# A change to a kernel

A Trainium2 kernel in raw Bass. Each change is traced through the code before it is run; then its result is given, and at the end why.

## The inputs

From the reference program:

~~~python
D_MODEL = 1024
BATCH = 1
SEQ = 512
DEPTH = 1
DEC_BATCH = 8
DEC_SEQ = 8
PAST_LEN = 2048
PAGE_SIZE = 128
HEAD_DIM = 64
MIX_WIDTH = D_MODEL
A_WIDTH = MIX_WIDTH // 2
B_WIDTH = MIX_WIDTH - A_WIDTH
A_HEADS = A_WIDTH // HEAD_DIM
B_HEADS = B_WIDTH // (2 * HEAD_DIM)
B_VDIM = 2 * HEAD_DIM
DILATIONS = ((128, 1), (512, 4), (2048, 16))
WINDOW_MAX = 2048
BAND_BLOCK = 128
D_FF = ((8 * D_MODEL // 3 + 127) // 128) * 128
ROPE_THETA = 10000.0
LN_EPS = 1e-5
RMS_EPS = 1e-5
DEEPNORM_ALPHA = (2.0 * DEPTH) ** 0.25
DEEPNORM_BETA = (8.0 * DEPTH) ** -0.25
FFN_RES = 0.5
N_ADA = 9
QKV_SPLITS = (A_WIDTH, 2 * A_WIDTH, 3 * A_WIDTH,
              3 * A_WIDTH + 2 * B_HEADS * HEAD_DIM,
              3 * A_WIDTH + 4 * B_HEADS * HEAD_DIM)
QKV_WIDTH = 3 * A_WIDTH + 4 * B_HEADS * HEAD_DIM + B_HEADS * B_VDIM
kernel_name = "hybrid_dilated_diff_attn_decoder_step"
_drawn_inputs = setup_inputs
def setup_inputs(seed: int = 0) -> dict:
    key = jax.random.key(seed)
    ks = jax.random.split(key, 24)
    f32 = jnp.float32
    n_pages = PAST_LEN // PAGE_SIZE
    n_pool = (DEC_BATCH * n_pages * 5) // 4
    w_buf = min(WINDOW_MAX, PAST_LEN)
    def nrm(k, shape, scale=1.0):
        return jax.random.normal(k, shape, f32) * scale
    perm = jax.random.permutation(ks[8], n_pool)
    page_table = perm[: DEC_BATCH * n_pages].reshape(DEC_BATCH, n_pages).astype(jnp.int32)
    return {
        "x_prompt": nrm(ks[0], (BATCH, SEQ, D_MODEL)),
        "x_sample": nrm(ks[1], (DEC_BATCH, DEC_SEQ, D_MODEL)),
        "c_prompt": nrm(ks[2], (BATCH, D_MODEL)),
        "c_sample": nrm(ks[3], (DEC_BATCH, D_MODEL)),
        "cache_win_k": nrm(ks[4], (DEPTH, DEC_BATCH, w_buf, A_HEADS, HEAD_DIM)),
        "cache_win_v": nrm(ks[5], (DEPTH, DEC_BATCH, w_buf, A_HEADS, HEAD_DIM)),
        "cache_diff_k": nrm(ks[6], (DEPTH, n_pool, PAGE_SIZE, B_HEADS, 2, HEAD_DIM)),
        "cache_diff_v": nrm(ks[7], (DEPTH, n_pool, PAGE_SIZE, B_HEADS, B_VDIM)),
        "page_table": page_table,
        "ln_g": 1.0 + nrm(ks[9], (DEPTH, 3, D_MODEL), 0.02),
        "ln_b": nrm(ks[10], (DEPTH, 3, D_MODEL), 0.02),
        "w_ada": nrm(ks[11], (DEPTH, D_MODEL, N_ADA * D_MODEL), D_MODEL ** -0.5),
        "b_ada": nrm(ks[12], (DEPTH, N_ADA * D_MODEL), 0.02),
        "ffn1_w_in": nrm(ks[13], (DEPTH, D_MODEL, 2 * D_FF), D_MODEL ** -0.5),
        "ffn1_w_out": nrm(ks[14], (DEPTH, D_FF, D_MODEL), DEEPNORM_BETA * D_FF ** -0.5),
        "ffn2_w_in": nrm(ks[15], (DEPTH, D_MODEL, 2 * D_FF), D_MODEL ** -0.5),
        "ffn2_w_out": nrm(ks[16], (DEPTH, D_FF, D_MODEL), DEEPNORM_BETA * D_FF ** -0.5),
        "w_qkv": nrm(ks[17], (DEPTH, D_MODEL, QKV_WIDTH), D_MODEL ** -0.5),
        "w_o": nrm(ks[18], (DEPTH, MIX_WIDTH, D_MODEL), DEEPNORM_BETA * MIX_WIDTH ** -0.5),
        "diff_lambda": nrm(ks[19], (DEPTH, 4, HEAD_DIM), 0.1),
        "subln_g": 1.0 + nrm(ks[20], (DEPTH, B_VDIM), 0.02),
    }
def setup_inputs(seed=0):
    import zlib
    import numpy as np
    out = dict(_drawn_inputs(seed))
    spreads = {}
    factors = {'diff_lambda': 3.619, 'subln_g': 29.619, 'cache_win_k': 3.828, 'cache_win_v': 3.541}
    for name, (base, spread) in spreads.items():
        noise = np.random.default_rng([zlib.crc32(name.encode()), seed]).standard_normal(out[name].shape)
        drawn = base * np.exp(spread * noise) if base else spread * noise
        out[name] = __import__('jax').numpy.asarray(drawn.astype(out[name].dtype))
    for name, factor in factors.items():
        out[name] = (out[name] * factor).astype(out[name].dtype)
    return out
~~~

## The kernel

This version passes the check below. Parts that the changes do not touch are left out, as marked.

~~~python
import math
from contextlib import ExitStack
import concourse.bass as bass
import numpy as np
from concourse import mybir
F32 = mybir.dt.float32
F32R = mybir.dt.float32r
I32 = mybir.dt.int32
ALU = mybir.AluOpType
ACT = mybir.ActivationFunctionType
AX_X = mybir.AxisListType.X
ds = bass.ds
P = 128
D = 1024
DB = D // P
NPR = 512
PT_ = NPR // P
NB = 8
NS = 8
NSM = NB * NS
T = NPR + NSM
# ... lines 22 to 26 left out
NC_ = 1 + NB
# ... lines 28 to 30 left out
QW = 512
E = 64
PAST = 2048
PAGE = 128
NPAGE = PAST // PAGE
# ... lines 36 to 40 left out
MASKED = -1e30
WCH = HB * P
# ... lines 43 to 48 left out
A_TILES = A_EVERY + A_REST
A_KEYS = A_TILES * P
A_CHUNKS = (3, 3, 2, 2)
B_CHUNKS = (4, 4, 4, 4)
KV_TILES = A_TILES + NPAGE
RING = KV_TILES // 2
NEWW = 2 * NSM - NS
def constants():
# ... lines 57 to 64 left out
    def log_count(delta):
# ... lines 66 to 68 left out
        return np.where(n > 0, np.log(np.maximum(n, 1)), MASKED).astype(np.float32)
    row, col = np.arange(P)[:, None], np.arange(NPR)[None, :]
    delta = row + (NPR - P) - col
    causal = np.where(delta >= 0, 0.0, MASKED).astype(np.float32)
    every = (np.arange(A_EVERY)[:, None] + STEP * np.arange(P)[None, :]).ravel()
    g, q = np.divmod(np.arange(P), REST_Q)
    rest = (PAST - DENSE + A_EVERY + np.arange(A_REST)[:, None] + (STEP * g + A_REST * q)[None, :]).ravel()
# ... lines 76 to 85 stand in the diff
    }
def build(nc, x_prompt, x_sample, c_prompt, c_sample, win_k, win_v, diff_k, diff_v, page_table, ln_g, ln_b,
          w_ada, b_ada, f1_in, f1_out, f2_in, f2_out, w_qkv, w_o, diff_lambda, subln_g,
          ident_d, rope_d, mask_a_d, mask_b_d, past_a_d, new_ab_d,
          y_prompt, y_sample, wkp, wvp, wks, wvs, dkp, dvp, dks, dvs):
    with ExitStack() as ctx:
        sems = {}
        def sem(name):
            if name not in sems:
                sems[name] = ctx.enter_context(nc.semaphore(name))
            return sems[name]
        at = [nc.sbuf_base + (-nc.sbuf_base) % 64]
        def place(name, shape, dt=F32, offset=None):
            size = int(np.prod(shape[1:])) * 4
            where = at[0] if offset is None else offset
            if offset is None:
                at[0] += (size + 63) // 64 * 64
            assert where + size <= nc.sbuf_usable_end, name
            return nc.alloc_sbuf_tensor_at(name, shape, dt, offset=where), where + (size + 63) // 64 * 64
        ident, _ = place("ident", [P, P])
# ... lines 106 to 109 left out
        stat, _ = place("stat", [P, 64])
# ... lines 111 to 121 left out
        wlo, treg = place("wlo", [P, 2, WCH], F32R)
# ... lines 123 to 145 left out
        QT, o = place("QT", [P, 8, T], offset=freg)
        KT, o = place("KT", [P, 8, T], offset=o)
        V, o = place("V", [P, 2, PT_ + 1, QW], offset=o)
        PTo = o
# ... lines 150 to 169 stand in the diff
        VH0, o = place("VH0", [P, PT_, P], offset=o)
        PP, o = place("PP", [P, 4, NPR], offset=o)
        QP, o = place("QP", [P, 2, 2, P], offset=o)
# ... lines 173 to 176 left out
        assert o <= treg
# ... lines 178 to 208 left out
        ps = ctx.enter_context(nc.psum_tensor("ps", [P, 8, 512], F32))
        block = ctx.enter_context(nc.Block())
        def pairs(eng, n, body, tail=0, head=1):
# ... lines 212 to 270 left out
        def fuse_affine(st):
            eng = nc.gpsimd
            a, b = modT[:, 3 * st + 1, :, :], modT[:, 3 * st, :, :]
            wide = lambda c: colT[:, c + (st - 1) * DB:c + st * DB].unsqueeze(2).to_broadcast([P, DB, NC_])
# ... lines 275 to 353 left out
        def first_pool():
            eng = nc.gpsimd
            eng.wait_ge(sem("cols"), 2)
            for half in range(2):
# ... lines 358 to 361 left out
                wide = lambda i: modT[:, i, ds_, 1:NC_].unsqueeze(3).to_broadcast([P, 4, NB, NS])
# ... lines 363 to 365 left out
        def modulate_vector(st):
# ... lines 367 to 369 left out
            for d in range(DB):
# ... lines 371 to 380 left out
                if d == 3:
                    eng.wait_ge(sem("step_shi"), st + 2)
                    upper, low = sample_parts(st)
# ... lines 384 to 486 left out
        def quarters_pool():
            eng = nc.gpsimd
            eng.wait_ge(sem("ada_used"), 2 * NM)
            split = lambda ap: ap.rearrange("p d (b s) -> p d b s", s=NS)
            for k in range(2):
                rows_ = slice(4 * k, 4 * k + 4)
                wide = lambda i: modT[:, i, rows_, 1:NC_].unsqueeze(3).to_broadcast([P, 4, NB, NS])
# ... lines 494 to 508 left out
        def modulate_pool_sums():
# ... lines 510 to 512 left out
            split = lambda ap: ap.rearrange("p d (b s) -> p d b s", s=NS)
            wide = lambda i: modT[:, i, :, 1:NC_].unsqueeze(3).to_broadcast([P, DB, NB, NS])
# ... lines 515 to 529 left out
        def modulate_pool(st):
# ... lines 531 to 534 left out
            wide = lambda i: modT[:, i, :, 1:NC_].unsqueeze(3).to_broadcast([P, DB, NB, NS])
# ... lines 536 to 546 left out
        def project_tensor(st, ph, xhi, xlo):
# ... lines 548 to 555 left out
            def variance(d):
                pe.wait_ge(sem("step_sq"), st * DB + d + 1)
                for j in range(4):
                    r, c = quarter(j)
                    m = pe.matmul(ps[r, 5, 0:TQ], one_d[:, 0:32], squares(st)[:, d, c], start=(d == 0), stop=(d == DB - 1),
                                  tile_position=(0, 32 * j))
                m.then_inc(sem("step_var"), 1)
            def mean_quarters(x, first):
                for j in range(4):
                    r, c = quarter(j)
                    m = pe.matmul(ps[r, 4, 0:TQ], one_d[:, 0:32], x[:, c], start=first, stop=not first,
                                  tile_position=(0, 32 * j), skip_group_check=True)
# ... lines 568 to 830 left out
        A11, S2, S3, S1, A12, S4, A22 = range(7)
# ... lines 832 to 1279 left out
        def first_products(i, half):
# ... lines 1281 to 1284 left out
            for k in range(DB):
                for j in range(4):
                    m = pe.matmul(ps[32 * j:32 * j + 32, 4 + i, half * P:(half + 1) * P], cT[:, k, :],
                                  w[:, k, j * P:(j + 1) * P], start=(k == 0), stop=(k == DB - 1),
                                  tile_position=(0, 32 * j))
# ... lines 1290 to 1320 left out
        def ada_products(i, kh):
# ... lines 1322 to 1326 left out
            for k in range(4 * kh, 4 * kh + 4):
                for j in range(4):
                    m = pe.matmul(ps[32 * j:32 * j + 32, 4 + i % 2, 0:256], cT[:, k, :],
                                  wada[n % 4][:, k % 4, j * 256:(j + 1) * 256], start=(k == 0), stop=(k == DB - 1),
                                  tile_position=(0, 32 * j))
# ... lines 1332 to 1563 left out
        def qkv_tensor():
# ... lines 1565 to 1567 left out
            for g in range(6):
                for c in range(4):
                    if 4 * g + c >= BY_SLICE:
# ... lines 1571 to 1574 left out
                        for t in range(PT_ + 1):
                            if c == 0 and 5 * g + t >= 6:
                                g0, t0 = divmod(5 * g + t - 6, 5)
# ... lines 1578 to 1626 left out
        def qkv_vector():
            eng = nc.vector
            both = tmp[0:NSM, 3, 0:QW]
# ... lines 1630 to 1637 left out
            def rotate(g, t):
# ... lines 1639 to 1643 left out
                if t == PT_:
                    add_samples(g, both).then_inc(sem("both"), 1)
                    eng.wait_ge(sem("both"), ROTS.index(g) + 1)
# ... lines 1647 to 1661 left out
                eng.tensor_tensor(o[:, :, 1, :], q(0)[:, :, 1, :], q(1)[:, :, 0, :], ALU.add).then_inc(sem("rot"), 1)
# ... lines 1663 to 1674 left out
            sample_v(5)
        QUARTERS = 8
        LAG = 5
# ... lines 1678 to 1687 stand in the diff
            return 16 * (b * (DMAS[0][c] + DMAS[1][c]) + DMAS[0][c] + m * DMAS[1][c])
        def first_tile(i):
            return sum(CH[k // 4][k % 4] for k in range(i))
        def ring_tile(i, k):
            return (first_tile(i) + k) % RING
        def freed_quarters(b, i):
# ... lines 1694 to 1696 left out
            run, tile = divmod(old, KV_TILES)
            return QUARTERS * run + max(k for k in range(QUARTERS) if first_tile(k) <= tile) + 1
        def positive(n):
            return not isinstance(n, int) or n > 0
        def back(b, i, lag):
            return (b, i - lag) if i >= lag else (b - 1, i - lag + QUARTERS)
        def alive(b):
            return not isinstance(b, int) or 0 <= b < NB
        def mixer_of(b, run):
            return run if not isinstance(b, int) else int(b >= 4)
# ... lines 1707 to 1720 left out
        def turn_of(pm, b, i):
            return QUARTERS * b + i if pm == 0 else 16 + 4 * b + i // 2
# ... lines 1723 to 1736 left out
        LAST = NB - 1
        VALUES_LAST = 1
        def attend_loads():
# ... lines 1740 to 1745 left out
            def load(b, i, is_v):
# ... lines 1747 to 1756 left out
                if last:
                    eng.wait_ge(sem("d_kt"), 4 * (QUARTERS * LAST + 6))
                    eng.wait_ge(sem("v_landed3"), landed_at(LAST, 0, 3))
                elif free and is_v:
                    eng.wait_ge(sem("d_pv"), free)
# ... lines 1762 to 1765 left out
                if m == 0:
                    r0 = ring_tile(i, 0)
# ... lines 1768 to 1771 left out
                    eng.dma_start(ring[:, r0:r0 + n, :], src).then_inc(s, 16)
# ... lines 1773 to 1778 left out
        def attend_sync(load):
            eng = nc.sync
            def body(b, run):
                for i in quarters(b):
# ... lines 1783 to 1785 left out
                    if b == NB and vi > 5:
                        vi = 13 - vi
                    if alive(vb) and (vb, vi) not in ((0, 0), (0, 1), (0, 2), (0, 3)):
                        load(vb, vi, 1)
            each_sequence(body)
        def attend_pool():
            eng = nc.gpsimd
            eng.memset(stat[:, 6:7], 0.0).then_inc(sem("d_zero"), 1)
# ... lines 1794 to 1800 stand in the diff
                for i in quarters(b):
                    if not alive(b):
                        continue
                    m, c = divmod(i, 4)
                    n = QUARTERS * b + i
                    if c == 0:
                        if positive(n - 4):
# ... lines 1808 to 1816 stand in the diff
                            eng.wait_ge(sem("p_score"), n - 2)
                        for h in range(2):
                            r = slice(h * E, (h + 1) * E)
                            eng.tensor_copy(QP[r, h, q % 2, :],
                                            QT[r, ds(b, 1), q * P:(q + 1) * P].rearrange("p a t -> p (a t)")).then_inc(sem("p_query"), 1)
                        eng.wait_ge(sem("p_query"), n + 2)
                    if pm == 1 and i == 6 or pm == 0 and i in (2, 6):
                        hd = head_of(pm, b, i)
                        if positive(heads_before(pm, b)):
# ... lines 1826 to 1835 left out
        def attend_tensor():
# ... lines 1837 to 1839 left out
            def turn_keys(b, i, f):
                m, c = divmod(i, 4)
                nt, kw = CH[m][c], P
# ... lines 1843 to 1845 left out
                if positive(2 * q + f // 2):
                    pe.wait_ge(sem("d_kcv" if f % 2 else "d_kca"), 2 * q + f // 2)
                for k in range(nt):
                    mm = pe.transpose(ps[:, f % 2, k * kw:(k + 1) * kw], k_ring[:, ring_tile(i, k), f * P:(f + 1) * P], ident[0:kw, 0:kw])
                mm.then_inc(sem("d_kt"), 1)
            def scores(b, i):
                m, c = divmod(i, 4)
# ... lines 1853 to 1890 stand in the diff
                mm.then_inc(sem("d_pt"), 1)
            def tile_of(b, i, k):
                if isinstance(b, int) and (b, i) == (LAST, 7):
                    return k_ring[:, VALUES_LAST + k, :]
                return v_ring[:, ring_tile(i, k), :]
            def values(b, i):
# ... lines 1897 to 1915 stand in the diff
            def prompt_scores(b, i):
                q = i // 2
                n, w = QUARTERS * b + i, (q + 1) * P
                pe.wait_ge(sem("p_query"), n + 2)
                if positive(n):
# ... lines 1921 to 1923 left out
                for h in range(2):
                    r = slice(h * E, (h + 1) * E)
                    pe.matmul(ps[:, 5 + h, 0:w], QP[r, h, q % 2, :], KT[r, ds(b, 1), 0:w].rearrange("p a t -> p (a t)"), start=True,
                              stop=True, tile_position=(h * E, 0)).then_inc(sem("p_score"), 1)
            def prompt_turn(b, i, pm, lb, li):
                h, q = step_of(pm, i)
                r = turn_of(pm, b, i)
                pe.wait_ge(sem("p_norm"), r + 1)
                if positive(r):
# ... lines 1933 to 1939 stand in the diff
                mm.then_inc(sem("p_turn"), 1)
            def prompt_values_both(b):
                pe.wait_ge(sem("p_copied"), QUARTERS * b + QUARTERS)
                pe.wait_ge(sem("p_values"), 2 * b + 2)
                if positive(2 * b):
                    pe.wait_ge(sem("p_out"), 2 * b)
                for kt in range(PT_):
                    for h, (w, x) in enumerate(((VH0, PTp0), (VH1, PTp1))):
                        mm = pe.matmul(ps[h * E:(h + 1) * E, 7, kt * P:NPR], w[:, kt, 0:E], x[:, kt, kt * P:NPR], start=(kt == 0),
                                       stop=(kt == PT_ - 1), tile_position=(0, h * E), skip_group_check=True)
                mm.then_inc(sem("p_pv"), 2)
            def prompt_values(b):
# ... lines 1952 to 1958 left out
                for kt in range(PT_):
                    mm = pe.matmul(ps[:, 7, kt * P:NPR], VH0[:, kt, :], PTp0[:, kt, kt * P:NPR], start=(kt == 0), stop=(kt == PT_ - 1),
                                   skip_group_check=True)
                mm.then_inc(sem("p_pv"), 1)
            def mean_head(squares_):
                for j in range(PT_):
                    mm = pe.matmul(ps[32 * j:32 * j + 32, 7, 0:P], one_v[:, 0:32], squares_[:, j * P:(j + 1) * P], start=True,
                                   stop=True, tile_position=(0, 32 * j))
                mm.then_inc(sem("r_mean"), 1)
            def spread_head(inverse):
                for j in range(PT_):
                    mm = pe.matmul(ps[:, 7, j * P:(j + 1) * P], sel[:, j, :], inverse[:, 0:P], start=True, stop=True)
                mm.then_inc(sem("r_mean"), 1)
            def body(b, run):
                for i in quarters(b):
                    lb, li = back(b, i, LAG)
                    if alive(b):
                        turn_keys(b, i, 0)
                        if isinstance(b, int) and b == 0 and i == 0:
                            wait_value(pe, 5, PT_ - 1)
                        turn_keys(b, i, 1)
                        if isinstance(b, int) and b == 0 and i == 0:
                            wait_value(pe, 5, PT_)
                    if i % 4 == 1 and alive(b - 1):
                        pe.wait_ge(sem("d_on"), 2 * (b - 1) + i // 4 + 1)
                        pe.transpose(ps[:, 4, P:2 * P], On[:], ident[:]).then_inc(sem("d_ot"), 1)
# ... lines 1985 to 1996 stand in the diff
                    if alive(b) and i % 4 == 0:
                        scores_new(b, i)
                    if alive(tb) and is_turn(mixer_of(tb, run), ti):
                        prompt_turn(tb, ti, mixer_of(tb, run), lb, li)
                    if alive(lb):
                        values(lb, li)
                    if alive(b):
                        scores(b, i)
                    if ti == QUARTERS - 1 and alive(tb) and mixer_of(tb, run) == 0:
# ... lines 2006 to 2009 left out
                    if norm_head(b, i, run, 3):
                        pe.wait_ge(sem("r_sq"), b - 4)
                        mean_head(rms)
                    if norm_head(b, i, run, 6):
                        pe.wait_ge(sem("r_rs"), b - 4)
                        spread_head(rms)
            for b in range(NB):
                body(b, int(b >= 4))
# ... lines 2018 to 2035 stand in the diff
                    spread_head(rms_last)
                values(LAST, i)
            turn_out(1)
        def attend_scalar():
            eng = nc.scalar
            col = lambda k, i: stat[:, k + i % 4:k + i % 4 + 1]
            def evacuate(b, i, f):
# ... lines 2043 to 2047 left out
                eng.activation(KC[:, f, 0:w], ps[:, 0, 0:w], ACT.Copy).then_inc(sem("d_kca"), 1)
            def prompt_exp(b, i, pm):
                n, w = QUARTERS * b + i, (step_of(pm, i)[1] + 1) * P
                eng.wait_ge(sem("p_neg"), n + 1)
                eng.activation(PP[:, i % 4, 0:w], PP[:, i % 4, 0:w], ACT.Exp, bias=col(12, i), scale=1.0,
                               accum_out=col(16, i)).then_inc(sem("p_exp"), 1)
            def prompt_copy(b, i, pm):
                h, q = step_of(pm, i)
                eng.wait_ge(sem("p_turn"), turn_of(pm, b, i) + 1)
                free = heads_before(pm, b)
                if q == 0 and positive(free):
                    eng.wait_ge(sem("p_pv"), free)
                src = ps[:, 3, 0:(q + 1) * P].rearrange("p (k t) -> p k t", t=P)
                eng.activation(turned(pm, i)[:, 0:q + 1, q * P:(q + 1) * P], src, ACT.Copy).then_inc(sem("p_copied"), 1)
# ... lines 2062 to 2092 stand in the diff
                    if alive(tb) and is_turn(mixer_of(tb, run), ti):
                        prompt_copy(tb, ti, mixer_of(tb, run))
                    if i % 4 == 0 and alive(tb):
                        exp(tb, ti // 4)
                    if norm_head(b, i, run, 3):
                        eng.wait_ge(sem("p_out"), b + 4)
                        eng.activation(rms, QT[:, ds(b - 1, 1), 0:NPR].rearrange("p a t -> p (a t)"), ACT.Square).then_inc(sem("r_sq"), 1)
                    if norm_head(b, i, run, 4):
                        eng.wait_ge(sem("r_mean"), 2 * b - 9)
                        eng.activation(rms[:, 0:P], ps[:, 7, 0:P], ACT.Sqrt, bias=stat[:, 5:6], scale=1.0).then_inc(sem("r_std"), 1)
# ... lines 2103 to 2120 stand in the diff
            def evacuate(b, i, f):
                m, c = divmod(i, 4)
                w, q = chunk_keys(m, c), QUARTERS * b + i
                eng.wait_ge(sem("d_kt"), 4 * q + f + 1)
                if f == 1 and positive(q):
                    eng.wait_ge(sem("d_sc"), q)
                eng.tensor_copy(KC[:, f, 0:w], ps[:, 1, 0:w]).then_inc(sem("d_kcv"), 1)
            def prompt_top(b, i, pm):
# ... lines 2129 to 2133 left out
                eng.tensor_tensor_reduce(out=PP[:, i % 4, 0:w], in0=ps[:, 5 + i % 2, 0:w], in1=mask, scale=1.0, scalar=MASKED,
                                         op0=ALU.add, op1=ALU.max, accum_out=col(8, i)).then_inc(sem("p_max"), 1)
                eng.wait_ge(sem("p_max"), n + 1)
                eng.tensor_scalar(col(12, i), col(8, i), -1.0, None, ALU.mult).then_inc(sem("p_neg"), 1)
            def prompt_norm(b, i, pm):
# ... lines 2139 to 2141 left out
                eng.reciprocal(col(20, i), col(16, i)).then_inc(sem("p_rl"), 1)
# ... lines 2143 to 2146 left out
                elif h == 1:
                    eng.tensor_scalar(own, own, col(20, i), stat[:, 3:4], ALU.mult, ALU.mult).then_inc(sem("p_second"), 1)
                    eng.wait_ge(sem("p_second"), 4 * b - 16 + q + 1)
                    eng.scalar_tensor_tensor(out=first, in0=first, scalar=col(20, i - 1), in1=own,
                                             op0=ALU.mult, op1=ALU.add).then_inc(sem("p_norm"), 1)
            def prompt_out(b, pm):
# ... lines 2153 to 2172 stand in the diff
                        evacuate(b, i, 1)
                    if c == 1 and alive(b - 1):
                        eng.wait_ge(sem("d_ot"), u - 1)
                        turned_o = ps[:, 4, P:2 * P].rearrange("p (f x) -> p f x", f=4)
                        cols = ds(b * NS + NPR - NS, NS)
                        if m == 0:
                            for h in range(2):
                                r = slice(h * E, (h + 1) * E)
                                eng.tensor_copy(QT[r, 0:4, cols], turned_o[r, :, h * NS:(h + 1) * NS]).then_inc(sem("d_out"), 1)
                        else:
                            eng.tensor_scalar(part[:], turned_o[:, :, NS:2 * NS], stat[:, 3:4], None, ALU.mult).then_inc(sem("d_out"), 1)
                            eng.wait_ge(sem("d_out"), 2 * (u - 2) + 1)
                            eng.tensor_tensor(QT[:, 4:8, cols], part[:], turned_o[:, :, 0:NS], ALU.add).then_inc(sem("d_out"), 1)
                    if isinstance(b, int) and b == 4 and i == 0:
                        eng.wait_ge(sem("mask_landed"), 16)
                    if alive(b):
# ... lines 2189 to 2196 stand in the diff
                            eng.wait_ge(sem("d_snew"), u + 1)
                            if isinstance(b, int) and b == 0:
                                eng.wait_ge(sem("tables"), 4 * 16)
                            eng.tensor_tensor(S[m][:, o:o + NSM], ps[:, 5, 0:NSM], new_ab[:, m, NSM - NS - b * NS:2 * NSM - NS - b * NS],
                                              ALU.add).then_inc(sem("d_new"), 1)
# ... lines 2202 to 2223 stand in the diff
                    if norm_head(b, i, run, 7):
                        eng.wait_ge(sem("r_mean"), 2 * b - 8)
# ... lines 2226 to 2236 stand in the diff
            cols = slice(LAST * NS + NPR, LAST * NS + NPR + NS)
            def keep_first():
                eng.wait_ge(sem("d_ot"), 2 * LAST + 1)
                for h in range(2):
                    r = slice(h * E, (h + 1) * E)
                    eng.tensor_copy(QT[r, 0:4, cols], turned_o[r, :, h * NS:(h + 1) * NS]).then_inc(sem("d_out"), 1)
            def keep_second():
                eng.wait_ge(sem("d_ot"), 2 * LAST + 2)
                eng.tensor_scalar(part[:], turned_o[:, :, NS:2 * NS], stat[:, 3:4], None, ALU.mult).then_inc(sem("d_out"), 1)
                eng.wait_ge(sem("d_out"), 4 * LAST + 3)
                eng.tensor_tensor(QT[:, 4:8, cols], part[:], turned_o[:, :, 0:NS], ALU.add).then_inc(sem("d_out"), 1)
            def invert():
                eng.wait_ge(sem("r_std"), 4)
                eng.reciprocal(rms_last[:, 0:P], rms_last[:, 0:P]).then_inc(sem("r_rs"), 1)
            def lower(d):
                eng.wait_ge(sem("m_hhi"), d + 1)
                eng.tensor_tensor(hlo[:, d, :], QT[:, d, :], hhi[:, d, :].bitcast(F32), ALU.subtract).then_inc(sem("m_hlo"), 1)
# ... lines 2254 to 2261 stand in the diff
            lower(0)
            keep_second()
            lower(1)
# ... lines 2265 to 2268 left out
            head = QT[:, LAST, 0:NPR]
# ... lines 2270 to 2272 left out
            eng.reciprocal(tmp[:, 1, 0:4 * NSM], tmp[:, 1, 0:4 * NSM]).then_inc(sem("m_rms"), 1)
# ... lines 2274 to 2300 left out
            eng.wait_ge(sem("d_out"), 4 * LAST + 2)
            eng.wait_ge(sem("d_pv"), QUARTERS * LAST + 6)
# ... lines 2303 to 2307 left out
            eng.wait_ge(sem("d_out"), 4 * NB)
# ... lines 2309 to 2460 left out
~~~

## The check

Each version is built for the chip and then run in the instruction-level simulator with its race detector on. The run must end, and the outputs must be finite and agree with the reference within bounds. A version can fail by a data race, a semaphore race, a deadlock, NaN or inf, wrong values, a read of memory that it has not written, or a refusal by the build. The simulator fills memory that was never written with NaN and refuses most reads of bytes that still belong to an earlier tile. The race detector takes semaphore waits and drains, with what follows from them, as order. Queue order serves between TensorE's matmuls and transposes, except in the row-tile case below; on another engine it does not order a compute instruction's write after an earlier compute instruction's read, whatever the distance. It also counts as data races, when nothing orders them, two engines on one PSUM bank and 32-partition quadrant, reads included; two matmuls from different row tiles of one tiling mode into one bank and quadrant; and two Pool instructions in which different Q7 cores both read or both write the same 16 partitions, the cores being counted from each operand's start partition. A wait on an engine's compute instruction covers its earlier compute instructions. Most reads of SBUF or PSUM bytes last written under another tensor's name are refused, padding included.

## Change 1, to the kernel above

~~~diff
--- before.py
+++ after.py
@@ -76,10 +76,14 @@
     keys = np.concatenate([every, rest])
     query = (np.arange(P) % NS)[:, None]
     past = log_count(PAST + query - keys[None, :])
+    low = (np.arange(P) % 32 < 2 * NS)[:, None]
+    pieces = np.split(past, np.cumsum(np.array(A_CHUNKS) * P)[:-1], axis=1)
+    past = np.concatenate([np.where(low, pieces[0], pieces[1]), np.where(low, pieces[2], pieces[3])], axis=1)
     new = np.full((P, 2, NEWW), MASKED, np.float32)
     own = query - np.arange(NS)[None, :]
     new[:, 0, NSM - NS:NSM] = log_count(own)
     new[:, 1, NSM - NS:NSM] = np.where(own >= 0, 0.0, MASKED)
+    new[~low[:, 0]] = MASKED
     return {
         "ident": np.eye(P, dtype=np.float32), "rope": rope.reshape(P, -1),
         "mask_a": log_count(delta), "mask_b": causal, "past_a": past, "new_ab": new.reshape(P, -1),
@@ -150,20 +154,22 @@
         rot, o = place("rot", [P, PT_ + 1, QW], offset=o)
         rab, o = place("rab", [P, 2, QW], offset=o)
         PTd, o3 = place("PTd", [P, NPAGE + 1, P], offset=PTo)
-        S0, o3 = place("S0", [P, A_KEYS + NSM], offset=o3)
+        S0, o3 = place("S0", [P, A_KEYS // 2 + NSM], offset=o3)
         assert o3 <= o
         k_ring, o4 = place("k_ring", [P, RING, QW], offset=o)
         ropet, _ = place("ropet", [P, PT_ + 1, 2, E // 2], offset=o + (RING - 1) * QW * 4)
         pair, _ = place("pair", [P, DB, 2 * NSM], F32R, offset=o + (RING - 3) * QW * 4)
         mask_a, o = place("mask_a", [P, NPR], offset=o4)
-        past_a, o = place("past_a", [P, A_KEYS], offset=o)
+        past_a, o = place("past_a", [P, A_KEYS // 2], offset=o)
         v_ring, o = place("v_ring", [P, RING, QW], offset=hreg)
         KC, o = place("KC", [P, 4, QW], offset=o)
-        QB, o = place("QB", [P, 2, 4, 32], offset=o)
         On, o = place("On", [P, P], offset=o)
         part, o = place("part", [P, 4, NS], offset=o)
         assert o <= hend
-        S1, o = place("S1", [P, PAST + NSM], offset=treg)
+        S1, o = place("S1", [P, PAST // 2 + NSM], offset=treg)
+        fold_max, o = place("fold_max", [P, 4, 32], offset=o)
+        fold_sum, o = place("fold_sum", [P, 4, 32], offset=o)
+        QB, o = place("QB", [P, 2, 2, 4, 32], offset=o)
         assert o <= hreg
         S = (S0, S1)
         PTp0, o = place("PTp0", [P, PT_, NPR], offset=wreg[0])
@@ -1678,10 +1684,15 @@
         DRAIN = 6
         HEADS = 4 * 2 + 4
         CH = (A_CHUNKS, B_CHUNKS)
-        WID = (A_KEYS, PAST)
+        WID = (A_KEYS // 2, PAST // 2)
+        HR = 2 * NS
         DMAS = ((1, 1, 1, 1), (4, 4, 4, 4))
         def tile0(m, c):
             return sum(CH[m][:c])
+        def pair_tile(m, c):
+            return CH[m][0] if c >= 2 else 0
+        def turned_ahead(u, c):
+            return 3 * u + min(c, 2)
         def chunk_keys(m, c):
             return CH[m][c] * P
         def landed_at(b, m, c):
@@ -1794,7 +1805,9 @@
             eng.wait_ge(qkv.used, qkv.chunks)
             eng.memset(QB[:], 0.0).then_inc(sem("d_zero"), 1)
             eng.memset(QP[:], 0.0).then_inc(sem("d_zero"), 1)
-            eng.wait_ge(sem("d_zero"), 3)
+            eng.memset(fold_max[:], 0.0).then_inc(sem("d_zero"), 1)
+            eng.memset(fold_sum[:], 0.0).then_inc(sem("d_zero"), 1)
+            eng.wait_ge(sem("d_zero"), 5)
             eng.wait_ge(sem("qk_copied"), 4 * (PT_ + 1))
             def body(b, run):
                 pm = mixer_of(b, run)
@@ -1808,9 +1821,10 @@
                             eng.wait_ge(sem("d_sc"), n - 4)
                         for h in range(2):
                             r = slice(h * E, (h + 1) * E)
-                            eng.tensor_copy(QB[r, m, :, h * NS:(h + 1) * NS],
-                                            QT[r, 4 * m:4 * m + 4, ds(b * NS + NPR, NS)]).then_inc(sem("d_qb"), 1)
-                        eng.wait_ge(sem("d_qb"), 4 * b + 2 * m + 2)
+                            for z in range(2):
+                                eng.tensor_copy(QB[r, m, z, :, HR * z + h * NS:HR * z + (h + 1) * NS],
+                                                QT[r, 4 * m:4 * m + 4, ds(b * NS + NPR, NS)]).then_inc(sem("d_qb"), 1)
+                        eng.wait_ge(sem("d_qb"), 8 * b + 4 * m + 4)
                     if i % 2 == 0:
                         q = i // 2
                         if positive(n - 2):
@@ -1853,38 +1867,36 @@
                 w, q = chunk_keys(m, c), QUARTERS * b + i
                 pe.wait_ge(sem("d_kca"), 2 * q + 2)
                 pe.wait_ge(sem("d_kcv"), 2 * q + 2)
-                if positive(q):
-                    pe.wait_ge(sem("d_smax"), q)
+                if c % 2 == 0 and positive(q // 2):
+                    pe.wait_ge(sem("d_smax"), q // 2)
                 for f in range(4):
-                    mm = pe.matmul(ps[32 * f:32 * f + 32, 2, 0:w], QB[:, m, f, :], KC[:, f, 0:w], start=True, stop=True,
-                                   tile_position=(0, 32 * f))
+                    mm = pe.matmul(ps[32 * f:32 * f + 32, 2, 0:w], QB[:, m, c % 2, f, :], KC[:, f, 0:w], start=(c % 2 == 0),
+                                   stop=(c % 2 == 1), tile_position=(0, 32 * f), skip_group_check=True)
                 mm.then_inc(sem("d_sc"), 1)
             def scores_new(b, i):
                 m = i // 4
-                pe.wait_ge(sem("d_qb"), 4 * b + 2 * m + 2)
+                pe.wait_ge(sem("d_qb"), 8 * b + 4 * m + 4)
                 pe.wait_ge(sem("p_max"), QUARTERS * b + i + 1)
                 for f in range(4):
-                    mm = pe.matmul(ps[32 * f:32 * f + 32, 5, 0:NSM], QB[:, m, f, :], KT[:, 4 * m + f, NPR:T], start=True, stop=True,
+                    mm = pe.matmul(ps[32 * f:32 * f + 32, 5, 0:NSM], QB[:, m, 0, f, :], KT[:, 4 * m + f, NPR:T], start=True, stop=True,
                                    tile_position=(0, 32 * f))
                 mm.then_inc(sem("d_snew"), 1)
             def turn_weights(b, i, new, bank=3, prompt_turns=0):
                 m, c = divmod(i, 4)
                 u = 2 * b + m
-                if bank == 3 and not new and positive(prompt_turns):
+                if bank == 3 and positive(prompt_turns):
                     pe.wait_ge(sem("p_copied"), prompt_turns)
-                if c == 0 and not new:
+                if c == 0:
                     pe.wait_ge(sem("d_exp"), u + 1)
                 if bank != 3:
                     pe.wait_ge(sem("d_kca"), 2 * QUARTERS * NB)
                     pe.wait_ge(sem("d_kcv"), 2 * QUARTERS * NB)
-                elif isinstance(b, int) and (b, i) == (LAST, 7):
-                    pe.wait_ge(sem("d_ptc"), 5 * u + 1)
-                elif not new and positive(5 * u + c):
-                    pe.wait_ge(sem("d_ptc"), 5 * u + c + (c > 0))
+                elif positive(turned_ahead(u, c)):
+                    pe.wait_ge(sem("d_ptc"), turned_ahead(u, c))
                 if new:
-                    mm = pe.transpose(ps[0:NSM, 2, 0:P], S[m][:, WID[m]:WID[m] + NSM], ident[:])
+                    mm = pe.transpose(ps[0:NSM, bank, 0:P], S[m][:, WID[m]:WID[m] + NSM], ident[:])
                 else:
-                    t0, kw = tile0(m, c), P
+                    t0, kw = pair_tile(m, c), P
                     for k in range(CH[m][c]):
                         o = (t0 + k) * P
                         mm = pe.transpose(ps[0:kw, bank, k * P:(k + 1) * P], S[m][:, o:o + kw], ident[:])
@@ -1897,19 +1909,20 @@
                 m, c = divmod(i, 4)
                 u = 2 * b + m
                 pe.wait_ge(sem(f"v_landed{c}"), landed_at(b, m, c))
-                pe.wait_ge(sem("d_ptc"), 5 * u + c + 2)
+                pe.wait_ge(sem("d_ptc"), turned_ahead(u, c) + 1)
                 if c == 0 and positive(2 * u):
                     pe.wait_ge(sem("d_out"), 2 * u)
                 for k in range(CH[m][c]):
                     tile = tile0(m, c) + k
                     kw = P
                     for f in range(4):
-                        mm = pe.matmul(ps[32 * f:32 * f + 32, 4, 0:P], PTd[0:kw, tile, 32 * f:32 * f + 32],
+                        r0 = 32 * f + HR * (c % 2)
+                        mm = pe.matmul(ps[32 * f:32 * f + HR, 4, 0:P], PTd[0:kw, pair_tile(m, c) + k, r0:r0 + HR],
                                        tile_of(b, i, k)[:, f * P:(f + 1) * P], start=(tile == 0), stop=(tile == sum(CH[m]) - 1),
                                        tile_position=(0, 32 * f), skip_group_check=True)
-                    if tile == 0:
+                    if c == 1 and k == 0:
                         for f in range(4):
-                            pe.matmul(ps[32 * f:32 * f + 32, 4, 0:P], PTd[0:NSM, NPAGE, 32 * f:32 * f + 32],
+                            pe.matmul(ps[32 * f:32 * f + HR, 4, 0:P], PTd[0:NSM, NPAGE, 32 * f:32 * f + HR],
                                       V[0:NSM, m, PT_, f * P:(f + 1) * P], start=False, stop=False,
                                       tile_position=(0, 32 * f), skip_group_check=True)
                 mm.then_inc(sem("d_pv"), 1)
@@ -1933,7 +1946,7 @@
                     pe.wait_ge(sem("p_copied"), r)
                 if alive(lb):
                     m, c = divmod(li, 4)
-                    pe.wait_ge(sem("d_ptc"), 5 * (2 * lb + m) + c + (c > 0) + 1)
+                    pe.wait_ge(sem("d_ptc"), turned_ahead(2 * lb + m, c) + 1)
                 src = (i - pm) % 4
                 for kt in range(q + 1):
                     mm = pe.transpose(ps[:, 3, kt * P:(kt + 1) * P], PP[:, src, kt * P:(kt + 1) * P], ident[:])
@@ -1985,12 +1998,8 @@
                     if alive(b) and i % 2 == 0:
                         prompt_scores(b, i)
                     tb, ti = back(b, i, 1)
-                    if alive(lb):
-                        if li % 4 == 0 and alive(b):
-                            pe.wait_ge(sem("d_smax"), QUARTERS * b + i)
-                        turn_weights(lb, li, False, prompt_turns=turn_of(mixer_of(tb, run), tb, ti))
-                        if li % 4 == 0:
-                            turn_weights(lb, li, True)
+                    if alive(lb) and li % 4 != 3:
+                        turn_weights(lb, li, li % 4 == 1, prompt_turns=turn_of(mixer_of(tb, run), tb, ti))
                     if alive(b):
                         turn_keys(b, i, 2)
                         turn_keys(b, i, 3)
@@ -2018,18 +2027,15 @@
             def turn_out(m):
                 pe.wait_ge(sem("d_on"), 2 * LAST + m + 1)
                 pe.transpose(ps[:, 4, P:2 * P], On[:], ident[:]).then_inc(sem("d_ot"), 1)
-            turn_weights(LAST, 3, False, prompt_turns=turn_of(1, LAST, 7))
             prompt_turn(LAST, 7, 1, LAST, 3)
             values(LAST, 3)
             prompt_values(LAST)
             turn_out(0)
             turn_weights(LAST, 4, False, prompt_turns=turn_of(1, LAST, 7) + 1)
-            turn_weights(LAST, 4, True)
-            turn_weights(LAST, 5, False, 0)
+            turn_weights(LAST, 5, True, 0)
             turn_weights(LAST, 6, False, 1)
             pe.wait_ge(sem("r_sq"), 4)
             mean_head(rms_last)
-            turn_weights(LAST, 7, False)
             for i in range(4, 8):
                 if i == 7:
                     pe.wait_ge(sem("r_rs"), 4)
@@ -2062,31 +2068,29 @@
             def copy_weights(b, i, new, bank=3):
                 m, c = divmod(i, 4)
                 u = 2 * b + m
-                g = 1 if new else c + (c > 0)
-                eng.wait_ge(sem("d_pt"), 5 * u + g + 1)
-                if positive(4 * u + c - 3) and not new:
-                    eng.wait_ge(sem("d_pv"), 4 * u + c - 3)
+                g = turned_ahead(0, c)
+                eng.wait_ge(sem("d_pt"), 3 * u + g + 1)
+                if positive(4 * u + c - 2) and not new:
+                    eng.wait_ge(sem("d_pv"), 4 * u + c - 2)
                 if new:
-                    eng.activation(PTd[0:NSM, NPAGE, :], ps[0:NSM, 2, 0:P], ACT.Copy).then_inc(sem("d_ptc"), 1)
+                    eng.activation(PTd[0:NSM, NPAGE, :], ps[0:NSM, bank, 0:P], ACT.Copy).then_inc(sem("d_ptc"), 1)
                 else:
-                    t0, nt, kw = tile0(m, c), CH[m][c], P
+                    t0, nt, kw = pair_tile(m, c), CH[m][c], P
                     eng.activation(PTd[0:kw, t0:t0 + nt, :], ps[0:kw, bank, 0:nt * P].rearrange("p (t r) -> p t r", r=P),
                                    ACT.Copy).then_inc(sem("d_ptc"), 1)
             def exp(b, m):
                 w = WID[m] + NSM
                 eng.wait_ge(sem("d_neg"), 2 * b + m + 1)
                 eng.activation(S[m][:, 0:w], S[m][:, 0:w], ACT.Exp, bias=stat[:, 41:42], scale=1.0,
-                               accum_out=stat[:, 42:43]).then_inc(sem("d_exp"), 1)
+                               accum_out=fold_sum[:, 0, 0:1]).then_inc(sem("d_exp"), 1)
             def body(b, run):
                 for i in quarters(b):
                     lb, li = back(b, i, LAG)
                     tb, ti = back(b, i, 1)
                     if alive(b):
                         evacuate(b, i, 0)
-                    if alive(lb):
-                        copy_weights(lb, li, False)
-                    if alive(lb) and li % 4 == 0:
-                        copy_weights(lb, li, True)
+                    if alive(lb) and li % 4 != 3:
+                        copy_weights(lb, li, li % 4 == 1)
                     if alive(b):
                         evacuate(b, i, 2)
                         prompt_exp(b, i, mixer_of(b, run))
@@ -2103,18 +2107,15 @@
             for g in (1, 4):
                 eng.wait_ge(sem(f"kept{g}"), 16 * (PT_ + 1))
             over_sequences(eng, body)
-            copy_weights(LAST, 3, False)
             prompt_copy(LAST, 7, 1)
             exp(LAST, 1)
             eng.wait_ge(sem("p_out"), HEADS)
             eng.activation(rms_last, QT[:, LAST, 0:NPR], ACT.Square).then_inc(sem("r_sq"), 1)
             copy_weights(LAST, 4, False)
-            copy_weights(LAST, 4, True)
-            copy_weights(LAST, 5, False, 0)
+            copy_weights(LAST, 5, True, 0)
             copy_weights(LAST, 6, False, 1)
             eng.wait_ge(sem("r_mean"), 7)
             eng.activation(rms_last[:, 0:P], ps[:, 7, 0:P], ACT.Sqrt, bias=stat[:, 5:6], scale=1.0).then_inc(sem("r_std"), 1)
-            copy_weights(LAST, 7, False)
         def attend_vector():
             eng = nc.vector
             col = lambda k, i: stat[:, k + i % 4:k + i % 4 + 1]
@@ -2153,20 +2154,43 @@
                 n = 1 if pm else 2
                 eng.wait_ge(sem("p_pv"), heads_before(pm, b) + n)
                 eng.tensor_copy(QT[:, ds(b, 1), 0:NPR].rearrange("p a t -> p (a t)"), ps[:, 7, :]).then_inc(sem("p_out"), n)
+            both = lambda ap: ap.rearrange("p (a c) -> p a c", a=2)
+            wide = lambda ap: ap.unsqueeze(1).to_broadcast([P, 2, HR])
             def top(b, i):
                 m, c = divmod(i, 4)
-                w, o = chunk_keys(m, c), tile0(m, c) * P
+                w, o = chunk_keys(m, c), pair_tile(m, c) * P
                 bias = past_a[:, o:o + w] if m == 0 else stat[:, 6:7].to_broadcast([P, w])
                 eng.wait_ge(sem("d_sc"), QUARTERS * b + i + 1)
                 eng.tensor_tensor_reduce(out=S[m][:, o:o + w], in0=ps[:, 2, 0:w], in1=bias, scale=1.0, scalar=MASKED,
-                                         op0=ALU.add, op1=ALU.max, accum_out=stat[:, 32 + c:33 + c]).then_inc(sem("d_smax"), 1)
+                                         op0=ALU.add, op1=ALU.max, accum_out=stat[:, 32 + c // 2:33 + c // 2]).then_inc(sem("d_smax"), 1)
+            def invert_sum(u, m):
+                eng.wait_ge(sem("d_exp"), u + 1)
+                eng.transpose(fold_sum[:, 1, :], fold_sum[:, 0, :]).then_inc(sem("d_rl"), 1)
+                eng.wait_ge(sem("d_rl"), 4 * u + 1)
+                eng.tensor_tensor(both(fold_sum[:, 2, :]), wide(fold_sum[:, 1, 0:HR]), wide(fold_sum[:, 1, HR:32]),
+                                  ALU.add).then_inc(sem("d_rl"), 1)
+                eng.wait_ge(sem("d_rl"), 4 * u + 2)
+                eng.transpose(fold_sum[:, 3, :], fold_sum[:, 2, :]).then_inc(sem("d_rl"), 1)
+                eng.wait_ge(sem("d_rl"), 4 * u + 3)
+                eng.reciprocal(stat[:, 43 + m:44 + m], fold_sum[:, 3, 0:1]).then_inc(sem("d_rl"), 1)
+            def negate_top(u):
+                eng.reduce_max(fold_max[:, 0, 0:1], stat[:, 32:35], AX_X).then_inc(sem("d_mall"), 1)
+                eng.wait_ge(sem("d_mall"), 4 * u + 1)
+                eng.transpose(fold_max[:, 1, :], fold_max[:, 0, :]).then_inc(sem("d_mall"), 1)
+                eng.wait_ge(sem("d_mall"), 4 * u + 2)
+                eng.tensor_tensor(both(fold_max[:, 2, :]), wide(fold_max[:, 1, 0:HR]), wide(fold_max[:, 1, HR:32]),
+                                  ALU.max).then_inc(sem("d_mall"), 1)
+                eng.wait_ge(sem("d_mall"), 4 * u + 3)
+                eng.transpose(fold_max[:, 3, :], fold_max[:, 2, :]).then_inc(sem("d_mall"), 1)
+                eng.wait_ge(sem("d_mall"), 4 * u + 4)
+                eng.tensor_scalar(stat[:, 41:42], fold_max[:, 3, 0:1], -1.0, None, ALU.mult).then_inc(sem("d_neg"), 1)
             def body(b, run):
                 for i in quarters(b):
                     m, c = divmod(i, 4)
                     u = 2 * b + m
                     o = WID[m]
                     if c == 1 and alive(b - 1):
-                        eng.wait_ge(sem("d_rl"), u - 1)
+                        eng.wait_ge(sem("d_rl"), 4 * (u - 1))
                         eng.wait_ge(sem("d_pv"), 4 * (u - 2) + 4)
                         eng.tensor_scalar(On[:], ps[:, 4, 0:P], stat[:, 43 + m:44 + m], None, ALU.mult).then_inc(sem("d_on"), 1)
                     if alive(b):
@@ -2189,8 +2213,7 @@
                         prompt_top(b, i, mixer_of(b, run))
                     pb, pi = back(b, i, 2)
                     if c == 1 and alive(pb):
-                        eng.wait_ge(sem("d_exp"), u)
-                        eng.reciprocal(stat[:, 44 - m:45 - m], stat[:, 42:43]).then_inc(sem("d_rl"), 1)
+                        invert_sum(u - 1, 1 - m)
                     if alive(b):
                         evacuate(b, i, 3)
                         if c == 0:
@@ -2202,22 +2225,20 @@
                         prompt_norm(b, i, mixer_of(b, run))
                         if c == 1:
                             eng.wait_ge(sem("d_new"), u + 1)
-                            eng.reduce_max(stat[:, 36:37], S[m][:, o:o + NSM], AX_X).then_inc(sem("d_mnew"), 1)
+                            eng.reduce_max(stat[:, 34:35], S[m][:, o:o + NSM], AX_X).then_inc(sem("d_mnew"), 1)
                     for pm, lag in ((0, 2), (1, 3)):
                         hb, hi_ = back(b, i, lag)
                         if hi_ == QUARTERS - 1 and alive(hb) and mixer_of(hb, run) == pm:
                             prompt_out(hb, pm)
-                    if alive(b):
+                    if alive(b) and c % 2 == 1:
                         top(b, i)
                     if alive(b) and c == 3:
-                        eng.wait_ge(sem("d_smax"), QUARTERS * b + i + 1)
+                        eng.wait_ge(sem("d_smax"), 2 * u + 2)
                         eng.wait_ge(sem("d_mnew"), u + 1)
                         if positive(u):
                             eng.wait_ge(sem("d_neg"), u)
-                            eng.wait_ge(sem("d_rl"), u)
-                        eng.reduce_max(stat[:, 40:41], stat[:, 32:37], AX_X).then_inc(sem("d_mall"), 1)
-                        eng.wait_ge(sem("d_mall"), u + 1)
-                        eng.tensor_scalar(stat[:, 41:42], stat[:, 40:41], -1.0, None, ALU.mult).then_inc(sem("d_neg"), 1)
+                            eng.wait_ge(sem("d_rl"), 4 * u)
+                        negate_top(u)
                     if norm_head(b, i, run, 5):
                         eng.wait_ge(sem("r_std"), b - 4)
                         eng.reciprocal(rms[:, 0:P], rms[:, 0:P]).then_inc(sem("r_rs"), 1)
@@ -2226,11 +2247,11 @@
                         head = QT[:, ds(b - 1, 1), 0:NPR].rearrange("p a t -> p (a t)")
                         eng.scalar_tensor_tensor(out=head, in0=head, scalar=stat[:, 4:5], in1=ps[:, 7, :],
                                                  op0=ALU.mult, op1=ALU.mult).then_inc(sem("r_rms"), 1)
-            eng.wait_ge(sem("d_zero"), 3)
+            eng.wait_ge(sem("d_zero"), 5)
             for b in range(NB):
                 body(b, int(b >= 4))
             def weigh_out(m):
-                eng.wait_ge(sem("d_rl"), 2 * LAST + m + 1)
+                eng.wait_ge(sem("d_rl"), 4 * (2 * LAST + m + 1))
                 eng.wait_ge(sem("d_pv"), 4 * (2 * LAST + m) + 4)
                 eng.tensor_scalar(On[:], ps[:, 4, 0:P], stat[:, 43 + m:44 + m], None, ALU.mult).then_inc(sem("d_on"), 1)
             turned_o = ps[:, 4, P:2 * P].rearrange("p (f x) -> p f x", f=4)
@@ -2254,8 +2275,7 @@
             weigh_out(0)
             prompt_out(LAST, 1)
             keep_first()
-            eng.wait_ge(sem("d_exp"), 2 * NB)
-            eng.reciprocal(stat[:, 44:45], stat[:, 42:43]).then_inc(sem("d_rl"), 1)
+            invert_sum(2 * LAST + 1, 1)
             invert()
             split_lo(wo, 0, 0)
             weigh_out(1)
~~~

### Trace

1. The diff, hunk by hunk.
- constants: `past` is folded to `A_KEYS // 2` columns by `low` (partition % 32 < 16); `new` is MASKED on high rows.
- Placement: `S0`, `past_a`, `S1` are halved; `fold_max`, `fold_sum` and a doubled `QB` follow `S1` from `treg`.
- New helpers: `WID` halved, `HR` = 16, `pair_tile`, `turned_ahead`.
- Pool: two more memsets (`d_zero` 5), four `QB` copies per unit (`d_qb`).
- `scores`: a chunk pair accumulates in bank 2; `d_smax` counts pairs.
- `turn_weights`: three turns per unit; the new-key turn moves from bank 2 to `bank`.
- `values`: 16-row outputs into bank 4; new-key values move to c == 1.
- `prompt_turn`, TensorE body and tail, `copy_weights`, ScalarE body and tail: `d_pt`, `d_ptc`, `d_pv` recounted; no turn at c == 3.
- VectorE: `top` on odd chunks; `invert_sum`, `negate_top`; `d_rl`, `d_mall` count four per unit.

2. Space. Per partition `S1` is (1024 + 64)·4 = 4352 bytes, the folds 512 each, `QB` 2·2·4·32·4 = 2048; together 7424 against the old `S1` of 8448. These bytes lie inside the old `S1`, and the memsets stand after `eng.wait_ge(qkv.used, qkv.chunks)`. `assert o <= hreg` holds.

3. Score accumulation. `QB[..., z, ...]` holds queries in columns 16z..16z+15 and zeros elsewhere. Chunk c even starts bank 2 and fills the low rows; c odd adds the high rows. Does a pair share its width? `A_CHUNKS` (3,3,2,2) and `B_CHUNKS` (4,4,4,4) do. Each f writes its own quadrant, so one start does not clear another's bits. The old new-key transpose into bank 2 is gone, so nothing interrupts the group. The mask is (3+2)·128 = 640 = 1280/2 columns, and `pair_tile(0,2)·P` = 384 matches the second piece.

4. Counts. `d_qb` reaches 8b+4m+4 after unit (b,m), as `scores_new` waits. `d_smax` rises twice per unit: `scores` at q=2 waits 1 (top of i=1), at q=4 waits 2, at q=62 waits 31. `d_pt` and `d_ptc` rise three times per unit (c = 0, new, 2); `copy_weights` waits 3u+1, 3u+2, 3u+3, and `turn_weights` waits 3u, 3u+1, 3u+2, each the previous copy out of bank 3. `values` waits 3u+1, 3u+2, 3u+3, 3u+3, so c=1 has the new weights. Overwriting `PTd`: c=0 waits `d_pv` 4u−2, covering chunks 0 and 1 of u−1; c=2 waits 4u. A B unit's tile 3 was read by A chunks 2 and 3? For u=1, c=0 writes tiles 0..3 and waits `d_pv` 2 only, while A chunks 2 and 3 read tiles 3..4. The copy also waits `d_pt` 4, the turn of li=4, which TensorE issues in the iteration after `values(lb, 3)`. A wait on that instruction covers the engine's earlier ones, so the question closes. The tail for u=15 waits `d_ptc` 45 and `d_pt` 46, 47, 48, reachable totals.

5. `prompt_turn` at c=3 waits `d_ptc` 3u+3, already met; the new-key turn now waits `p_copied` because `not new` was dropped. Bank 3 alternates between turns and ScalarE copies with a wait each way.

6. New VectorE operands. The Trainium skill, VectorE: DVE Perf Modes, describes the DVE transpose as independent 32×32 blocks, SBUF to SBUF; a [128, 32] operand is four blocks. Column 0 becomes row 32f, the `tensor_tensor` combines entries j and 16+j, and the second transpose returns the result to both rows. Both inputs start at partition 0. `fold_*[:, 0, 1:32]` is the memset zero, and slots 1 to 3 are written before being read. `exp(u+1)` rewrites `fold_sum[:, 0, 0:1]` after `d_neg`, which follows `d_rl` 4u in count. `stat[:, 32:35]` is written by two tops and the new-key maximum, waited on through `d_smax` 2u+2 and `d_mnew`.

7. Bank 4, the changed output shape. `values` now writes `ps[32 * f:32 * f + HR, 4, 0:P]`, rows 0..15 of each quadrant. The reader is unchanged: `eng.tensor_scalar(On[:], ps[:, 4, 0:P], stat[:, 43 + m:44 + m], ...)` reads all 128 partitions. Who writes rows 16..31 of each quadrant, columns 0..127? Not `values`. The Trainium skill, PSUM, states that a start clears bits, not data, so the old bytes stay readable. Printed earlier writers under the same name `ps` are `first_products` (`4 + i`, 32 rows per j, `half * P`), `ada_products` (`4 + i % 2`, columns 0:256, all four quadrants) and `mean_quarters`. So the bytes have been written, and with ordinary finite sums; the last writer before attention lies in lines left out.

8. Where do the stale rows go? `On` rows 16..31 become stale × reciprocal, finite because the folded sum is positive on both halves. `pe.transpose(ps[:, 4, P:2 * P], On[:], ident[:])` moves them to columns x = 16..31 of `turned_o`. The readers take `h * NS:(h + 1) * NS`, `NS:2 * NS` and `0:NS`, all below 16, so stale values reach no output. The transpose writes columns 128..255 and does not feed columns 0..127 back.

9. The group in bank 4. Tile 0 starts each quadrant; later chunks add with `r0` = 32f + 16·(c % 2), selecting the half that holds that chunk's weights. The new-key matmul contracts 64 rows with a 16-column stationary operand at `tile_position=(0, 32 * f)`, row tile 0, output at a multiple of 32. Is the `On` transpose issued inside a group, clearing its bits? It stands at i % 4 == 1 before `values(lb, li)` with li % 4 == 0 (i=1 gives li=4, i=5 gives li=0), so the start follows it.

10. Removed waits. `d_smax` before the c=0 turn guarded bank 2 for the new-key transpose, which has left that bank. `S[m]` rewritten by `top(u+2)`: S0 of b−1 is last turned at i=7 (li=2) of b−1, before `scores(b,1)`, whose `d_sc` `top` waits on. S1 of b−1 is turned at i=1..3 of b, and rewritten from i=4 after `d_snew`. In the tail the new turn uses bank 0 after the `d_kca`/`d_kcv` totals, and its copy reads `bank` 0.

11. Cycle test. `scores(b, even)` needs `top` of the previous odd iteration, whose own wait is on that iteration's `scores`. `invert_sum(u−1)` at c=1 needs `exp` issued at i % 4 == 0, which needs `d_neg` from c=3 before it; the c=0 turn at i % 4 == 1 needs the same `exp`. Every edge points backward in iteration order.

12. Weighing. No count disagrees and no unordered access was found. The riskiest new access is the full-partition read of `ps[:, 4, 0:P]` over rows that `values` no longer writes; `ada_products` writing `ps[32 * j:32 * j + 32, 4 + i % 2, 0:256]` closes it, and the `turned_o` slices below 16 discard those rows. Next in risk is the builder's treatment of 16-row matmul outputs and the DVE transpose. The version should pass.

Verdict before the run: it passes the check (chance of passing: 77 in 100).

### Result

The version passed the check.

## Why change 1 passed

A near version failed with a data race:

~~~text
PsumBankConflict: PSUM bank conflict (core 0): DVE READ(ps) and the earlier PE WRITE(ps) both use PSUM bank 4, partitions 0-31, and nothing orders them: the earlier instruction is PE instruction #4498 and engine DVE is only synchronized with PE instructions through #4493.
Prior Instruction I-15439 :  PE Matmult out=[dt.float32@ps_set+2304:[[4096, 64], [1, 128]]] in=[dt.float32@ident_49_set:[[128, 128], [1, 128]], dt.float32@S1_97_set+1024:[[1088, 128], [1, 64]]] start_tensor_calc=True stop_tensor_calc=True is_transpose=True tile_size=(128, 64) tile_position=(0, 0)  update:S[d_pt]++1
[cut]
~~~

From that version to this one (the hunks that bear on the fault; 5 others are left out):

~~~diff
--- before.py
+++ after.py
@@ -1693,5 +1693,5 @@
             return CH[m][0] if c >= 2 else 0
         def turned_ahead(u, c):
-            return 3 * u + (2 if c >= 2 else 0)
+            return 3 * u + min(c, 2)
         def chunk_keys(m, c):
             return CH[m][c] * P
@@ -1885,15 +1885,15 @@
                 m, c = divmod(i, 4)
                 u = 2 * b + m
-                if bank == 3 and not new and positive(prompt_turns):
+                if bank == 3 and positive(prompt_turns):
                     pe.wait_ge(sem("p_copied"), prompt_turns)
-                if c == 0 and not new:
+                if c == 0:
                     pe.wait_ge(sem("d_exp"), u + 1)
                 if bank != 3:
                     pe.wait_ge(sem("d_kca"), 2 * QUARTERS * NB)
                     pe.wait_ge(sem("d_kcv"), 2 * QUARTERS * NB)
-                elif not new and positive(turned_ahead(u, c)):
+                elif positive(turned_ahead(u, c)):
                     pe.wait_ge(sem("d_ptc"), turned_ahead(u, c))
                 if new:
-                    mm = pe.transpose(ps[0:NSM, 4, 2 * P:3 * P], S[m][:, WID[m]:WID[m] + NSM], ident[:])
+                    mm = pe.transpose(ps[0:NSM, bank, 0:P], S[m][:, WID[m]:WID[m] + NSM], ident[:])
                 else:
                     t0, kw = pair_tile(m, c), P
@@ -1999,8 +1999,6 @@
                         prompt_scores(b, i)
                     tb, ti = back(b, i, 1)
-                    if alive(lb) and li % 2 == 0:
-                        turn_weights(lb, li, False, prompt_turns=turn_of(mixer_of(tb, run), tb, ti))
-                        if li % 4 == 0:
-                            turn_weights(lb, li, True)
+                    if alive(lb) and li % 4 != 3:
+                        turn_weights(lb, li, li % 4 == 1, prompt_turns=turn_of(mixer_of(tb, run), tb, ti))
                     if alive(b):
                         turn_keys(b, i, 2)
@@ -2071,10 +2069,10 @@
                 m, c = divmod(i, 4)
                 u = 2 * b + m
-                g = 1 if new else turned_ahead(0, c)
+                g = turned_ahead(0, c)
                 eng.wait_ge(sem("d_pt"), 3 * u + g + 1)
                 if positive(4 * u + c - 2) and not new:
                     eng.wait_ge(sem("d_pv"), 4 * u + c - 2)
                 if new:
-                    eng.activation(PTd[0:NSM, NPAGE, :], ps[0:NSM, 4, 2 * P:3 * P], ACT.Copy).then_inc(sem("d_ptc"), 1)
+                    eng.activation(PTd[0:NSM, NPAGE, :], ps[0:NSM, bank, 0:P], ACT.Copy).then_inc(sem("d_ptc"), 1)
                 else:
                     t0, nt, kw = pair_tile(m, c), CH[m][c], P
~~~

The delicate place is the PSUM bank of the new-key transpose. The near version wrote it to `ps[0:NSM, 4, 2 * P:3 * P]`, and the `not new` conditions before `d_exp` and `d_ptc` let it skip those waits. The message's offset 2304 = 4·512 + 256 is that slice, and `S1_97_set+1024` is `WID[1]`, so li = 4 and i = 1.

The reader is likely `eng.tensor_copy(QT[r, 0:4, cols], turned_o[r, :, h * NS:(h + 1) * NS])`, which waits on `d_ot`. Between #4493 and #4498 lie four instructions, which fits the four `B_CHUNKS` transposes issued after the `On` transpose.

The columns are disjoint (128..255 against 256..383). The rule, stated in the Trainium skill, PSUM — Partial Sum Buffer, and applied in the message, is that two engines on one bank and quadrant collide whatever the addresses.

This version writes `ps[0:NSM, bank, 0:P]`. In the loop that is bank 3, which no printed VectorE line reads. The turn waits on `p_copied` and on `d_ptc` at `turned_ahead(u, 1)` = 3u + 1, and its copy waits on `d_pt` 3u + 2.

The same VectorE read stands in the passing version. There `pe.wait_ge(sem("d_out"), 2 * u)` holds back the next bank-4 write, made by `values`. A run on the chip: not run.

The trace in hindsight. Steps 4, 5 and 10 decided it: bank 3 with a wait each way, bank 0 in the tail. Step 6 names too low a count in "follows `d_rl` 4u": `exp(u+1)` needs `negate_top(u+1)`, whose wait is 4(u + 1) = 4u + 4, and that count is what covers `invert_sum(u)`. Step 11 ends too broadly in "Every edge points backward in iteration order": by its own words `top` waits on the `scores` of its own iteration, so that edge rests on the order inside the iteration. Step 12 ranked the stale rows of bank 4 first, while the near run failed on bank ordering; no step set VectorE's bank-4 reads against the `d_out` wait in `values`. Step 7 rested partly on left-out lines for the last writer of bank 4. The pass settles, for the build and simulator only, the 16-row matmul outputs, the DVE transpose and the read of the rows that `values` skips.

To carry over. When a change gives a TensorE output a new place in PSUM, list every other engine's access to that bank and quadrant, not just to those columns, and find the wait that orders each pair in both directions.
